# A change to a kernel

A Trainium2 kernel in Tile. Each change is traced through the code before it is run; then its result is given, and at the end why.

## The reference

~~~python
import jax, jax.numpy as jnp
from jax import lax
import numpy as np
D_MODEL = 1024
BATCH = 1
SEQ = 1024
DEPTH = 1
D_MIX = D_MODEL
D_A = D_MIX // 2
D_B = D_MIX - D_A
HEAD_DIM = 64
N_GROUPS_A = D_A // HEAD_DIM
N_GROUPS_B = D_B // HEAD_DIM
K_SHORT = 3
K_CONFORMER = 31
K_FFN = 3
D_FF = 2816
D_IN = 3 * D_A + 2 * D_B
RMS_EPS = 1e-6
LN_EPS = 1e-5
kernel_name = "hybrid_shortconv_conformer_convffn_block"
def rmsnorm(x, g):
    xf = x.astype(jnp.float32)
    y = xf * lax.rsqrt(jnp.mean(xf * xf, axis=-1, keepdims=True) + RMS_EPS)
    return (y * g.astype(jnp.float32)).astype(x.dtype)
def layernorm(x, g, b):
    xf = x.astype(jnp.float32)
    mu = jnp.mean(xf, axis=-1, keepdims=True)
    var = jnp.mean(jnp.square(xf - mu), axis=-1, keepdims=True)
    y = (xf - mu) * lax.rsqrt(var + LN_EPS)
    return (y * g.astype(jnp.float32) + b.astype(jnp.float32)).astype(x.dtype)
def dwconv(x, w):
    k, c = w.shape
    rhs = w[:, None, :].astype(x.dtype)
    return lax.conv_general_dilated(
        x, rhs, window_strides=(1,), padding=[(k // 2, k // 2)],
        dimension_numbers=("NWC", "WIO", "NWC"), feature_group_count=c)
def setup_inputs(seed: int = 0) -> dict:
    key = jax.random.key(seed)
    ks = jax.random.split(key, 16)
    f32 = jnp.float32
    def nrm(k, shape, scale):
        return jax.random.normal(k, shape, f32) * scale
    return {
        "x": jax.random.normal(ks[0], (BATCH, SEQ, D_MODEL), f32),
        "norm_mix_g": 1.0 + nrm(ks[1], (DEPTH, D_MODEL), 0.05),
        "w_in": nrm(ks[2], (DEPTH, D_MODEL, D_IN), D_MODEL ** -0.5),
        "conv_a_w": nrm(ks[3], (DEPTH, K_SHORT, D_A), K_SHORT ** -0.5),
        "conv_b_w": nrm(ks[4], (DEPTH, K_CONFORMER, D_B), K_CONFORMER ** -0.5),
        "conv_b_b": nrm(ks[5], (DEPTH, D_B), 0.02),
        "ln_b_g": 1.0 + nrm(ks[6], (DEPTH, D_B), 0.05),
        "ln_b_b": nrm(ks[7], (DEPTH, D_B), 0.02),
        "w_out": nrm(ks[8], (DEPTH, D_MIX, D_MODEL), D_MIX ** -0.5),
        "norm_ffn_g": 1.0 + nrm(ks[9], (DEPTH, D_MODEL), 0.05),
        "w_gate": nrm(ks[10], (DEPTH, D_MODEL, D_FF), D_MODEL ** -0.5),
        "w_up": nrm(ks[11], (DEPTH, D_MODEL, D_FF), D_MODEL ** -0.5),
        "conv_ffn_w": nrm(ks[12], (DEPTH, K_FFN, D_FF), K_FFN ** -0.5),
        "w_down": nrm(ks[13], (DEPTH, D_FF, D_MODEL), D_FF ** -0.5),
        "norm_final_g": 1.0 + nrm(ks[14], (D_MODEL,), 0.05),
    }
def reference(x, norm_mix_g, w_in, conv_a_w, conv_b_w, conv_b_b, ln_b_g, ln_b_b,
              w_out, norm_ffn_g, w_gate, w_up, conv_ffn_w, w_down, norm_final_g):
    for l in range(DEPTH):
        h = rmsnorm(x, norm_mix_g[l])
        z = jnp.einsum("bsd,de->bse", h, w_in[l])
        a_h, a_bg, a_cg, b_val, b_gate = jnp.split(
            z, [D_A, 2 * D_A, 3 * D_A, 3 * D_A + D_B], axis=-1)
        y_a = a_bg * dwconv(a_cg * a_h, conv_a_w[l])
        u = b_val * jax.nn.sigmoid(b_gate)
        u = dwconv(u, conv_b_w[l]) + conv_b_b[l].astype(u.dtype)
        y_b = jax.nn.silu(layernorm(u, ln_b_g[l], ln_b_b[l]))
        y = jnp.concatenate([y_a, y_b], axis=-1)
        x = x + jnp.einsum("bse,ed->bsd", y, w_out[l])
        h = rmsnorm(x, norm_ffn_g[l])
        g = dwconv(jnp.einsum("bsd,df->bsf", h, w_gate[l]), conv_ffn_w[l])
        v = jnp.einsum("bsd,df->bsf", h, w_up[l])
        x = x + jnp.einsum("bsf,fd->bsd", jax.nn.silu(g) * v, w_down[l])
    return rmsnorm(x, norm_final_g)
_drawn_inputs = setup_inputs
def setup_inputs(seed=0):
    import zlib
    import numpy as np
    out = dict(_drawn_inputs(seed))
    spreads = {}
    factors = {'conv_b_b': 4.19, 'ln_b_b': 7.642}
    for name, (base, spread) in spreads.items():
        noise = np.random.default_rng([zlib.crc32(name.encode()), seed]).standard_normal(out[name].shape)
        drawn = base * np.exp(spread * noise) if base else spread * noise
        out[name] = __import__('jax').numpy.asarray(drawn.astype(out[name].dtype))
    for name, factor in factors.items():
        out[name] = (out[name] * factor).astype(out[name].dtype)
    return out
~~~

## The kernel

This version passes the check below.

~~~python
from contextlib import ExitStack
import concourse.bass as bass
import concourse.tile as tile
from concourse import mybir
from concourse._compat import with_exitstack
F32 = mybir.dt.float32
F32R = mybir.dt.float32r
AF = mybir.ActivationFunctionType
ALU = mybir.AluOpType
PSUM = bass.MemoryType.PSUM
P = 128
S = 1024
H = 512
D = 1024
KD = D // P
D_A = 512
NJ = D_A // P
NCT = 2560 // P
NF = 2816 // P
KC = 31
RMS_EPS = 1e-6
LN_EPS = 1e-5
CHUNKS = [3] * 6 + [4]
STARTS = [sum(CHUNKS[:i]) for i in range(len(CHUNKS))]
UPAD = 16
UW = S + 2 * UPAD
G_MIX, G_FFN, G_FIN = 0, 8, 16
W_A = 24
W_B = W_A + 3 * NJ
B_B = W_B + KC * NJ
LN_G = B_B + NJ
LN_B = LN_G + NJ
W_F = LN_B + NJ
NCONST = W_F + 3 * NF
@with_exitstack
def block_kernel(ctx: ExitStack, tc, xT, win, wout, wgate, wup, wdown, consts, outT):
    nc = tc.nc
    cpool = ctx.enter_context(tc.tile_pool(name="const", bufs=1))
    apool = ctx.enter_context(tc.tile_pool(name="arena", bufs=1))
    wraw = ctx.enter_context(tc.tile_pool(name="wraw", bufs=2))
    wspl = ctx.enter_context(tc.tile_pool(name="wspl", bufs=3))
    tmp = ctx.enter_context(tc.tile_pool(name="tmp", bufs=5))
    accp = ctx.enter_context(tc.tile_pool(name="accp", bufs=1))
    ps = ctx.enter_context(tc.tile_pool(name="ps", bufs=3, space=PSUM))
    psm = ctx.enter_context(tc.tile_pool(name="psm", bufs=2, space=PSUM))
    cst = cpool.tile([P, NCONST], F32, name="cst")
    ones = cpool.tile([P, P], F32, name="ones")
    eps_r = cpool.tile([P, 1], F32, name="eps_r")
    eps_l = cpool.tile([P, 1], F32, name="eps_l")
    R = [apool.tile([P, 8, H], F32R, name=f"r{i}") for i in range(6)]
    u = apool.tile([P, NJ * UW], F32, name="u")
    c = apool.tile([P, NJ * S], F32, name="c")
    rr = apool.tile([P, 2 * S], F32, name="rr")
    xa = apool.tile([P, 3 * S], F32, name="xa")
    h1 = [(R[0], R[1]), (R[2], R[3])]
    yA = [R[4], R[5]]
    yB = [R[0], R[1]]
    h2 = [(R[2], R[3]), (R[0], R[4])]
    ring = []
    for b in (R[5], R[1]):
        v = b.rearrange("p a t -> p (a t)").rearrange("p (s z t) -> p s z t", s=2, z=2)
        ring += [v[:, s] for s in range(2)]
    xs = [c.rearrange("p (k t) -> p k t", t=H), u[:, : 8 * H].rearrange("p (k t) -> p k t", t=H)]
    xr = [xa[:, i * S : i * S + S] for i in range(3)]
    xr += [rr[:, i * S : i * S + S] for i in range(2)]
    xr += [u[:, i * UW : i * UW + S] for i in range(3)]
    r1, rsq = rr[:, :S], rr[:, S:]
    r2 = c[:, :S]
    def f32(ap):
        return ap.bitcast(F32)
    def col(i):
        return cst[:, i : i + 1]
    def half(ap, h):
        return ap[:, h * H : h * H + H]
    def scratch(name):
        return tmp.tile([P, S], F32, tag="t", name=name)
    def psum():
        return ps.tile([P, S], F32, tag="mm", name="mm")
    def urgent():
        return tc.high_priority(offset=3000)
    order = []
    for j in range(NJ):
        order += [("in", 16 + j), ("in", 12 + j)]
    for j in range(NJ):
        order += [("in", j), ("in", 8 + j), ("in", 4 + j)]
    N_IN = len(order)
    order += [("out", 0, dp) for dp in range(4)]
    order += 2 * [("out", 1, dp) for dp in range(4)]
    N_OUT = len(order)
    ffn_idx, down_idx = {}, {}
    def add_ff(f):
        ffn_idx[f] = (len(order), len(order) + 1)
        order.extend([("g", f), ("u", f)])
    add_ff(0)
    for ci, n in enumerate(CHUNKS):
        last = ci == len(CHUNKS) - 1
        for f in range(STARTS[ci] + 1, STARTS[ci] + n):
            add_ff(f)
        if not last:
            add_ff(STARTS[ci + 1])
        for rep in range(2 if last else 1):
            for dp in range(4):
                down_idx[(ci, rep, dp)] = len(order)
                order.append(("d", STARTS[ci], n, dp))
    def w_src(key):
        if key[0] == "in":
            return win[key[1]]
        if key[0] == "out":
            return wout[key[1], key[2]]
        if key[0] == "d":
            return wdown[key[3], :, key[1] : key[1] + key[2]]
        return (wgate if key[0] == "g" else wup)[key[1]]
    prepped = {}
    def prep(idx):
        key = order[idx]
        down = key[0] == "d"
        n = key[2] * 256 if down else D
        raw = wraw.tile([P, D], F32, tag="raw", name=f"raw{idx}")
        hi = wspl.tile([P, D], F32R, tag="whi", name=f"whi{idx}")
        lo = wspl.tile([P, D], F32R, tag="wlo", name=f"wlo{idx}")
        eng = nc.gpsimd if 2 <= idx < N_OUT else nc.vector
        src = w_src(key)
        dst = raw[:, :n]
        if down:
            nc.sync.dma_start(dst.rearrange("p (f c) -> p f c", c=256), src)
        else:
            nc.sync.dma_start(dst, src)
        nc.scalar.activation(hi[:, :n], dst, AF.Copy)
        eng.tensor_tensor(out=lo[:, :n], in0=dst, in1=f32(hi[:, :n]), op=ALU.subtract)
        pat = "p (f c m) -> p f c m" if down else "p (k m) -> p k m"
        kw = dict(c=2, m=P) if down else dict(m=P)
        prepped[idx] = tuple(t[:, :n].rearrange(pat, **kw) for t in (hi, lo))
    nprep = [0]
    def get(idx, ahead=2):
        while nprep[0] <= min(idx + ahead, len(order) - 1):
            prep(nprep[0])
            nprep[0] += 1
        return prepped[idx]
    def mm3(out, whi, wlo, hi, lo, first, last):
        nc.tensor.matmul(out, whi, hi, start=first, stop=False)
        nc.tensor.matmul(out, whi, lo, start=False, stop=False)
        nc.tensor.matmul(out, wlo, hi, start=False, stop=last)
    def mm_half(pt, w, acts, h):
        for k in range(KD):
            mm3(half(pt, h), w[0][:, k, :], w[1][:, k, :], *acts(h, k), k == 0, k == KD - 1)
    def mm_both(outs, ws, acts):
        n = len(ws)
        for k, (wh, wl) in enumerate(ws):
            a = [acts(h, k) for h in range(2)]
            for w, z, s0, s1 in ((wh, 0, k == 0, False), (wh, 1, False, False), (wl, 0, False, k == n - 1)):
                for h in range(2):
                    nc.tensor.matmul(outs[h], w, a[h][z], start=s0, stop=s1)
    def mm_tile(idx, acts):
        whi, wlo = get(idx)
        pt = psum()
        mm_both([half(pt, 0), half(pt, 1)], [(whi[:, k, :], wlo[:, k, :]) for k in range(KD)], acts)
        return pt
    def mean_rstd(parts, out, eps, n):
        m = psm.tile([P, H], F32, tag="sm", name="mean")
        for i, a in enumerate(parts):
            nc.tensor.matmul(m, ones, a, start=i == 0, stop=i == len(parts) - 1)
        st = scratch("std")
        nc.scalar.activation(st[:, :H], m, AF.Sqrt, bias=eps, scale=1.0 / n)
        nc.vector.reciprocal(out, st[:, :H])
    def a1(h, k):
        return h1[h][0][:, k, :], h1[h][1][:, k, :]
    def a2(h, k):
        return h2[h][0][:, k, :], h2[h][1][:, k, :]
    nc.vector.memset(eps_r, RMS_EPS)
    nc.vector.memset(eps_l, LN_EPS)
    nc.vector.memset(ones, 1.0)
    warm = cpool.tile([P, 1], F32, name="warm")
    nc.scalar.activation(warm, eps_r, AF.Sqrt)
    nc.sync.dma_start(xs[0][:, 0, :], xT[0, :, 0])
    nc.gpsimd.dma_start(cst, consts)
    def load_h1(h, k):
        hi, lo = h1[h]
        x = xs[h][:, k, :]
        nc.scalar.activation(hi[:, k, :], x, AF.Copy, scale=col(G_MIX + k))
        nc.vector.scalar_tensor_tensor(lo[:, k, :], x, col(G_MIX + k), f32(hi[:, k, :]), ALU.mult, ALU.subtract)
    acc1 = [None, None]
    def sq_h1(h, k):
        x = xs[h][:, k, :]
        if k == 0:
            acc1[h] = scratch(f"acc{h}")
            nc.gpsimd.tensor_tensor(out=acc1[h][:, :H], in0=x, in1=x, op=ALU.mult)
        else:
            sq = scratch("sq")
            nc.scalar.activation(sq[:, :H], x, AF.Square)
            nc.gpsimd.tensor_tensor(out=acc1[h][:, :H], in0=acc1[h][:, :H], in1=sq[:, :H], op=ALU.add)
    def stat_h1(h):
        r = half(r1, h)
        mean_rstd([acc1[h][:, :H]], r, eps_r, D)
        nc.gpsimd.tensor_tensor(out=half(rsq, h), in0=r, in1=r, op=ALU.mult)
    w0 = get(0, 0)
    nc.sync.dma_start(xs[0][:, 1, :], xT[0, :, 1])
    for q in range(1, 4):
        nc.sync.dma_start(xs[0][:, 2 * q : 2 * q + 2, :], xT[0, :, 2 * q : 2 * q + 2])
    for k in range(KD):
        load_h1(0, k)
    w1 = get(1, 0)
    for q in range(2):
        nc.sync.dma_start(xs[1][:, 4 * q : 4 * q + 4, :], xT[1, :, 4 * q : 4 * q + 4])
    pg, pv = psum(), psum()
    mm_half(pg, w0, a1, 0)
    mm_half(pv, w1, a1, 0)
    for k in range(KD):
        sq_h1(0, k)
    for k in range(KD):
        load_h1(1, k)
    stat_h1(0)
    for k in range(KD):
        sq_h1(1, k)
    mm_half(pg, w0, a1, 1)
    mm_half(pv, w1, a1, 1)
    stat_h1(1)
    def uj(j, a, n):
        return u[:, j * UW + a : j * UW + a + n]
    def b_tile(j, pg, pv):
        g = scratch(f"g{j}")
        with urgent():
            nc.vector.tensor_tensor(out=g, in0=pg, in1=r1, op=ALU.mult)
            nc.scalar.activation(g, g, AF.Sigmoid)
            nc.gpsimd.tensor_tensor(out=g, in0=g, in1=r1, op=ALU.mult)
            nc.gpsimd.memset(uj(j, 0, UPAD), 0.0)
            nc.gpsimd.memset(uj(j, UPAD + S, UPAD), 0.0)
            nc.vector.tensor_tensor(out=uj(j, UPAD, S), in0=pv, in1=g, op=ALU.mult)
    def conv_b(j, h):
        acc = psm.tile([P, H], F32, tag="sm", name="cv")
        fin = half(c[:, j * S : j * S + S], h)
        for k in range(KC):
            src = uj(j, UPAD + h * H + k - KC // 2, H)
            w = col(W_B + j * KC + k)
            if k == 0:
                nc.vector.tensor_scalar(acc, src, w, col(B_B + j), op0=ALU.mult, op1=ALU.add)
            else:
                nc.vector.scalar_tensor_tensor(fin if k == KC - 1 else acc, src, w, acc, ALU.mult, ALU.add)
            yield
    def run(*gens):
        gens = list(gens)
        while gens:
            for g in list(gens):
                if next(g, 0) == 0:
                    gens.remove(g)
    def late():
        return tc.high_priority(offset=-LATE)
    LATE = 1200
    for j in range(NJ):
        if j:
            pg = mm_tile(2 * j, a1)
            pv = mm_tile(2 * j + 1, a1)
        b_tile(j, pg, pv)
        if j < NJ - 1:
            with late():
                run(conv_b(j, 0), conv_b(j, 1))
    with late():
        run(conv_b(3, 0))
    def split(y, hi, lo, lo_eng):
        nc.scalar.activation(hi, y, AF.Copy)
        lo_eng.tensor_tensor(out=lo, in0=y, in1=f32(hi), op=ALU.subtract)
    for j in range(NJ):
        base = 2 * NJ + 3 * j
        ph = mm_tile(base, a1)
        m = scratch(f"m{j}")
        y = scratch(f"y{j}")
        with urgent():
            nc.scalar.activation(m, ph, AF.Copy)
        pc = mm_tile(base + 1, a1)
        with urgent():
            nc.vector.tensor_tensor(out=m, in0=pc, in1=m, op=ALU.mult)
            nc.gpsimd.tensor_tensor(out=m, in0=m, in1=rsq, op=ALU.mult)
            nc.scalar.activation(y, m, AF.Copy, scale=col(W_A + 3 * j + 1))
            nc.vector.scalar_tensor_tensor(y[:, 1:], m[:, : S - 1], col(W_A + 3 * j), y[:, 1:], ALU.mult, ALU.add)
            nc.vector.scalar_tensor_tensor(y[:, : S - 1], m[:, 1:], col(W_A + 3 * j + 2), y[:, : S - 1], ALU.mult, ALU.add)
            nc.gpsimd.tensor_tensor(out=y, in0=y, in1=r1, op=ALU.mult)
        pb = mm_tile(base + 2, a1)
        with urgent():
            nc.vector.tensor_tensor(out=y, in0=pb, in1=y, op=ALU.mult)
            for h in range(2):
                split(half(y, h), yA[h][:, j, :], yA[h][:, NJ + j, :], nc.gpsimd)
    def layernorm(h):
        cc = [half(c[:, j * S : j * S + S], h) for j in range(NJ)]
        s = scratch("ln_s")
        nc.vector.tensor_tensor(out=s[:, :H], in0=cc[0], in1=cc[1], op=ALU.add)
        nc.vector.tensor_tensor(out=s[:, :H], in0=s[:, :H], in1=cc[2], op=ALU.add)
        nc.vector.tensor_tensor(out=s[:, :H], in0=s[:, :H], in1=cc[3], op=ALU.add)
        m = psm.tile([P, H], F32, tag="sm", name="mu")
        nc.tensor.matmul(m, ones, s[:, :H], start=True, stop=True)
        q = scratch("ln_q")
        for j in range(NJ):
            nc.vector.scalar_tensor_tensor(cc[j], m, -1.0 / D_A, cc[j], ALU.mult, ALU.add)
            if j < 2:
                nc.scalar.activation(half(q, j), cc[j], AF.Square)
            else:
                nc.scalar.activation(s[:, :H] if j == 2 else s[:, H:], cc[j], AF.Square)
        nc.vector.tensor_tensor(out=q, in0=q, in1=s, op=ALU.add)
        nc.vector.tensor_tensor(out=half(q, 0), in0=half(q, 0), in1=half(q, 1), op=ALU.add)
        mean_rstd([half(q, 0)], half(q, 1), eps_l, D_A)
        for j in range(NJ):
            nc.vector.tensor_tensor(out=cc[j], in0=cc[j], in1=half(q, 1), op=ALU.mult)
            nc.scalar.activation(cc[j], cc[j], AF.Silu, scale=col(LN_G + j), bias=col(LN_B + j))
            split(cc[j], yB[h][:, j, :], yB[h][:, NJ + j, :], nc.gpsimd)
    def ya(h, k):
        return yA[h][:, k, :], yA[h][:, NJ + k, :]
    def yb(h, k):
        return yB[h][:, k, :], yB[h][:, NJ + k, :]
    for dp in range(4):
        whi, wlo = (t.rearrange("p (e k) m -> p e k m", e=2) for t in get(N_IN + dp))
        for e in range(2):
            dt = 2 * dp + e
            for h in range(2):
                nc.sync.dma_start(half(xr[dt], h), xT[h, :, dt])
            pt = psum()
            mm_both([half(pt, 0), half(pt, 1)], [(whi[:, e, k, :], wlo[:, e, k, :]) for k in range(NJ)], ya)
            with urgent():
                nc.vector.tensor_tensor(out=xr[dt], in0=pt, in1=xr[dt], op=ALU.add)
    layernorm(0)
    with late():
        run(conv_b(3, 1))
    layernorm(1)
    for h in range(2):
        acc = accp.tile([P, H], F32, tag="acc", name=f"acc2{h}")
        for dp in range(4):
            whi, wlo = (t.rearrange("p (e k) m -> p e k m", e=2) for t in get(N_IN + 4 + 4 * h + dp))
            pt = psum()
            for e in range(2):
                dt = 2 * dp + e
                for k in range(NJ):
                    mm3(half(pt, e), whi[:, e, k, :], wlo[:, e, k, :], *yb(h, k), k == 0, k == NJ - 1)
                x = half(xr[dt], h)
                hi, lo = h2[h][0][:, dt, :], h2[h][1][:, dt, :]
                nc.vector.tensor_tensor(out=x, in0=half(pt, e), in1=x, op=ALU.add)
                nc.scalar.activation(hi, x, AF.Copy, scale=col(G_FFN + dt))
                nc.vector.scalar_tensor_tensor(lo, x, col(G_FFN + dt), f32(hi), ALU.mult, ALU.subtract)
                if dt == 0:
                    nc.scalar.activation(acc, x, AF.Square)
                else:
                    sq = scratch("sq")
                    nc.scalar.activation(sq[:, :H], x, AF.Square)
                    if dt < 7:
                        nc.gpsimd.tensor_tensor(out=acc, in0=acc, in1=sq[:, :H], op=ALU.add)
        mean_rstd([acc, sq[:, :H]], half(r2, h), eps_r, D)
    def ff(f):
        pg = mm_tile(ffn_idx[f][0], a2)
        g, cc, v = scratch("g"), scratch("cc"), scratch("v")
        w = W_F + 3 * f
        nc.vector.tensor_tensor(out=g, in0=pg, in1=r2, op=ALU.mult)
        nc.scalar.activation(cc, g, AF.Copy, scale=col(w + 1))
        nc.vector.scalar_tensor_tensor(cc[:, 1:], g[:, : S - 1], col(w), cc[:, 1:], ALU.mult, ALU.add)
        nc.vector.scalar_tensor_tensor(cc[:, : S - 1], g[:, 1:], col(w + 2), cc[:, : S - 1], ALU.mult, ALU.add)
        nc.scalar.activation(cc, cc, AF.Silu)
        pu = mm_tile(ffn_idx[f][1], a2)
        nc.vector.tensor_tensor(out=v, in0=pu, in1=r2, op=ALU.mult)
        nc.vector.tensor_tensor(out=cc, in0=v, in1=cc, op=ALU.mult)
        sl = ring[f % 4]
        split(cc, sl[:, 0, :], sl[:, 1, :], nc.vector)
    def down(ci):
        n, f0 = CHUNKS[ci], STARTS[ci]
        for dp in range(4):
            whi, wlo = get(down_idx[(ci, 0, dp)])
            for e in range(2):
                x = xr[2 * dp + e]
                pt = psum()
                ws = [(whi[:, i, e, :], wlo[:, i, e, :]) for i in range(n)]
                mm_both([half(pt, 0), half(pt, 1)], ws, lambda h, k: [half(ring[(f0 + k) % 4][:, z, :], h) for z in range(2)])
                nc.vector.tensor_tensor(out=x, in0=pt, in1=x, op=ALU.add)
    def down_last(ci, h):
        n, f0 = CHUNKS[ci], STARTS[ci]
        acc = accp.tile([P, H], F32, tag="acc", name=f"acc3{h}")
        pts, ws = {}, {}
        def mms(dt, fs):
            for i in fs:
                sl = ring[(f0 + i) % 4]
                whi, wlo = ws[dt // 2]
                mm3(half(pts[dt // 2], dt % 2), whi[:, i, dt % 2, :], wlo[:, i, dt % 2, :], half(sl[:, 0, :], h), half(sl[:, 1, :], h), i == 0, i == n - 1)
        def finish(dt):
            x = half(xr[dt], h)
            nc.vector.tensor_tensor(out=x, in0=half(pts[dt // 2], dt % 2), in1=x, op=ALU.add)
            if dt == 0:
                nc.scalar.activation(acc, x, AF.Square)
            else:
                sq = scratch("sq")
                nc.scalar.activation(sq[:, :H], x, AF.Square)
                if dt == 7:
                    return sq
                nc.vector.tensor_tensor(out=acc, in0=acc, in1=sq[:, :H], op=ALU.add)
        for dp in range(4):
            if dp < 3:
                ws[dp] = get(down_idx[(ci, h, dp)], 2 if h else 2 - dp)
                pts[dp] = psum()
                for e in range(2):
                    mms(2 * dp + e, range(n - 1) if h == 0 else range(n))
                    if h:
                        finish(2 * dp + e)
        if h == 0:
            for dt in range(6):
                mms(dt, [n - 1])
                finish(dt)
        ws[3] = get(down_idx[(ci, h, 3)])
        pts[3] = psum()
        for e in range(2):
            mms(6 + e, range(n))
            sq = finish(6 + e)
        r = half(r2, h)
        mean_rstd([acc, sq[:, :H]], r, eps_r, D)
        for dt in range(KD):
            o = scratch("o")
            nc.vector.scalar_tensor_tensor(o[:, :H], half(xr[dt], h), col(G_FIN + dt), r, ALU.mult, ALU.mult)
            (nc.sync if dt % 2 else nc.scalar).dma_start(outT[dt, :, h * H : h * H + H], o[:, :H])
    ff(0)
    for ci, n in enumerate(CHUNKS):
        for f in range(STARTS[ci] + 1, STARTS[ci] + n):
            ff(f)
        if ci + 1 < len(CHUNKS):
            ff(STARTS[ci + 1])
            down(ci)
        else:
            down_last(ci, 0)
            down_last(ci, 1)
def kernel(**inputs):
    import numpy as np
    import concourse.bacc as bacc
    from concourse.bass_utils import run_bass_kernel_spmd
    a = {k: np.asarray(v) for k, v in inputs.items()}
    def cols(w, n):
        return w.reshape(KD, P, n, P).transpose(2, 1, 0, 3).reshape(n, P, D)
    def per(v, n):
        return v.reshape(n, P).T
    def taps(w, n):
        return w.reshape(-1, n, P).transpose(2, 1, 0).reshape(P, -1)
    arrays = {
        "xT": a["x"][0].T.reshape(KD, P, 2, H).transpose(2, 1, 0, 3),
        "win": cols(a["w_in"][0], NCT),
        "wout": a["w_out"][0].reshape(2, NJ, P, 4, 2, P).transpose(0, 3, 2, 4, 1, 5).reshape(2, 4, P, D),
        "wgate": cols(a["w_gate"][0], NF),
        "wup": cols(a["w_up"][0], NF),
        "wdown": a["w_down"][0].reshape(NF, P, 4, 256).transpose(2, 1, 0, 3),
        "consts": np.concatenate(
            [
                per(a["norm_mix_g"][0], KD),
                per(a["norm_ffn_g"][0], KD),
                per(a["norm_final_g"], KD),
                taps(a["conv_a_w"][0], NJ),
                taps(a["conv_b_w"][0], NJ),
                per(a["conv_b_b"][0], NJ),
                per(a["ln_b_g"][0], NJ),
                per(a["ln_b_b"][0], NJ),
                taps(a["conv_ffn_w"][0], NF),
            ],
            axis=1,
        ),
    }
    arrays = {k: np.ascontiguousarray(v) for k, v in arrays.items()}
    nc = bacc.Bacc("TRN2", target_bir_lowering=False, num_devices=1)
    args = [nc.dram_tensor(k, v.shape, F32, kind="ExternalInput").ap() for k, v in arrays.items()]
    out = nc.dram_tensor("outT", (KD, P, S), F32, kind="ExternalOutput").ap()
    with tile.TileContext(nc) as tc:
        block_kernel(tc, *args, out)
    r = run_bass_kernel_spmd(nc, [arrays], core_ids=[0])
    y = r.results[0]["outT"].reshape(D, S).T
    return np.ascontiguousarray(y)[None]
~~~

## The check

Each version is built for the chip and then run in the instruction-level simulator with its race detector on. The run must end, and the outputs must be finite and agree with the reference within bounds. A version can fail by a data race, a semaphore race, a deadlock, NaN or inf, wrong values, a read of memory that it has not written, or a refusal by the build. The simulator fills memory that was never written with NaN and refuses most reads of bytes that still belong to an earlier tile. Tile gives a tile its slot at its first write; tiles of one tag take their slots in the order in which the code first writes them, while other ready work may be reordered; a deadlock over slots is found when the kernel is built. The race detector takes semaphore waits and drains, with what follows from them, as order. Queue order serves between TensorE's matmuls and transposes, except in the row-tile case below; on another engine it does not order a compute instruction's write after an earlier compute instruction's read, whatever the distance. It also counts as data races, when nothing orders them, two engines on one PSUM bank and 32-partition quadrant, reads included; two matmuls from different row tiles of one tiling mode into one bank and quadrant; and two Pool instructions in which different Q7 cores both read or both write the same 16 partitions, the cores being counted from each operand's start partition. A wait on an engine's compute instruction covers its earlier compute instructions. Most reads of SBUF or PSUM bytes last written under another tensor's name are refused, padding included.

## Change 1, to the kernel above

~~~diff
--- before.py
+++ after.py
@@ -23,6 +23,7 @@
 CHUNKS = [3] * 6 + [4]
 STARTS = [sum(CHUNKS[:i]) for i in range(len(CHUNKS))]
 UPAD = 16
+WB, TB = 4, 5
 UW = S + 2 * UPAD
 G_MIX, G_FFN, G_FIN = 0, 8, 16
 W_A = 24
@@ -38,20 +39,21 @@
     cpool = ctx.enter_context(tc.tile_pool(name="const", bufs=1))
     apool = ctx.enter_context(tc.tile_pool(name="arena", bufs=1))
     wraw = ctx.enter_context(tc.tile_pool(name="wraw", bufs=2))
-    wspl = ctx.enter_context(tc.tile_pool(name="wspl", bufs=3))
-    tmp = ctx.enter_context(tc.tile_pool(name="tmp", bufs=5))
+    wspl = ctx.enter_context(tc.tile_pool(name="wspl", bufs=WB))
+    tmp = ctx.enter_context(tc.tile_pool(name="tmp", bufs=TB))
     accp = ctx.enter_context(tc.tile_pool(name="accp", bufs=1))
+    stp = ctx.enter_context(tc.tile_pool(name="stp", bufs=1))
     ps = ctx.enter_context(tc.tile_pool(name="ps", bufs=3, space=PSUM))
     psm = ctx.enter_context(tc.tile_pool(name="psm", bufs=2, space=PSUM))
     cst = cpool.tile([P, NCONST], F32, name="cst")
     ones = cpool.tile([P, P], F32, name="ones")
+    ones_r = cpool.tile([P, P], F32R, name="ones_r")
     eps_r = cpool.tile([P, 1], F32, name="eps_r")
     eps_l = cpool.tile([P, 1], F32, name="eps_l")
     R = [apool.tile([P, 8, H], F32R, name=f"r{i}") for i in range(6)]
     u = apool.tile([P, NJ * UW], F32, name="u")
     c = apool.tile([P, NJ * S], F32, name="c")
     rr = apool.tile([P, 2 * S], F32, name="rr")
-    xa = apool.tile([P, 3 * S], F32, name="xa")
     h1 = [(R[0], R[1]), (R[2], R[3])]
     yA = [R[4], R[5]]
     yB = [R[0], R[1]]
@@ -61,13 +63,17 @@
         v = b.rearrange("p a t -> p (a t)").rearrange("p (s z t) -> p s z t", s=2, z=2)
         ring += [v[:, s] for s in range(2)]
     xs = [c.rearrange("p (k t) -> p k t", t=H), u[:, : 8 * H].rearrange("p (k t) -> p k t", t=H)]
-    xr = [xa[:, i * S : i * S + S] for i in range(3)]
-    xr += [rr[:, i * S : i * S + S] for i in range(2)]
-    xr += [u[:, i * UW : i * UW + S] for i in range(3)]
+    ub = [u[:, i * UW : i * UW + S] for i in range(NJ)]
+    cb = [c[:, i * S : i * S + S] for i in range(NJ)]
+    xr = ub[:2] + cb + ub[2:]
     r1, rsq = rr[:, :S], rr[:, S:]
-    r2 = c[:, :S]
+    r2 = r1
     def f32(ap):
         return ap.bitcast(F32)
+    def pool(out, a, b, op):
+        nc.gpsimd.tensor_tensor(out=out, in0=a, in1=b, op=op)
+    def minus(eng, out, a, b):
+        eng.tensor_tensor(out=out, in0=a, in1=b, op=ALU.subtract)
     def col(i):
         return cst[:, i : i + 1]
     def half(ap, h):
@@ -84,8 +90,7 @@
     for j in range(NJ):
         order += [("in", j), ("in", 8 + j), ("in", 4 + j)]
     N_IN = len(order)
-    order += [("out", 0, dp) for dp in range(4)]
-    order += 2 * [("out", 1, dp) for dp in range(4)]
+    order += 2 * [("out", dt) for dt in range(KD)]
     N_OUT = len(order)
     ffn_idx, down_idx = {}, {}
     def add_ff(f):
@@ -106,12 +111,12 @@
         if key[0] == "in":
             return win[key[1]]
         if key[0] == "out":
-            return wout[key[1], key[2]]
+            return wout[key[1]]
         if key[0] == "d":
             return wdown[key[3], :, key[1] : key[1] + key[2]]
         return (wgate if key[0] == "g" else wup)[key[1]]
     prepped = {}
-    def prep(idx):
+    def prep(idx, pieces=None, queue=None):
         key = order[idx]
         down = key[0] == "d"
         n = key[2] * 256 if down else D
@@ -120,16 +125,21 @@
         lo = wspl.tile([P, D], F32R, tag="wlo", name=f"wlo{idx}")
         eng = nc.gpsimd if 2 <= idx < N_OUT else nc.vector
         src = w_src(key)
-        dst = raw[:, :n]
-        if down:
-            nc.sync.dma_start(dst.rearrange("p (f c) -> p f c", c=256), src)
-        else:
-            nc.sync.dma_start(dst, src)
-        nc.scalar.activation(hi[:, :n], dst, AF.Copy)
-        eng.tensor_tensor(out=lo[:, :n], in0=dst, in1=f32(hi[:, :n]), op=ALU.subtract)
         pat = "p (f c m) -> p f c m" if down else "p (k m) -> p k m"
         kw = dict(c=2, m=P) if down else dict(m=P)
         prepped[idx] = tuple(t[:, :n].rearrange(pat, **kw) for t in (hi, lo))
+        def load(a, b):
+            if down:
+                nc.sync.dma_start(raw[:, :n].rearrange("p (f c) -> p f c", c=256), src)
+            else:
+                (queue or nc.sync).dma_start(raw[:, a:b], src[:, a:b])
+        def split_w(a, b):
+            nc.scalar.activation(hi[:, a:b], raw[:, a:b], AF.Copy)
+            minus(eng, lo[:, a:b], raw[:, a:b], f32(hi[:, a:b]))
+        if pieces is None:
+            load(0, n)
+            split_w(0, n)
+        return load, split_w
     nprep = [0]
     def get(idx, ahead=2):
         while nprep[0] <= min(idx + ahead, len(order) - 1):
@@ -155,13 +165,18 @@
         pt = psum()
         mm_both([half(pt, 0), half(pt, 1)], [(whi[:, k, :], wlo[:, k, :]) for k in range(KD)], acts)
         return pt
-    def mean_rstd(parts, out, eps, n):
-        m = psm.tile([P, H], F32, tag="sm", name="mean")
-        for i, a in enumerate(parts):
-            nc.tensor.matmul(m, ones, a, start=i == 0, stop=i == len(parts) - 1)
-        st = scratch("std")
-        nc.scalar.activation(st[:, :H], m, AF.Sqrt, bias=eps, scale=1.0 / n)
-        nc.vector.reciprocal(out, st[:, :H])
+    def total(a, eng):
+        m = psm.tile([P, H], F32, tag="sm", name="total")
+        st = stp.tile([P, S], F32R, tag="st", name="st")
+        hi, lo = st[:, :H], st[:, H:]
+        nc.scalar.activation(hi, a, AF.Copy)
+        minus(eng, lo, a, f32(hi))
+        nc.tensor.matmul(m, ones_r, hi, start=True, stop=False)
+        nc.tensor.matmul(m, ones_r, lo, start=False, stop=True)
+        return m
+    def rstd(m, std, out, eps, n):
+        nc.scalar.activation(std, m, AF.Sqrt, bias=eps, scale=1.0 / n)
+        nc.vector.reciprocal(out, std)
     def a1(h, k):
         return h1[h][0][:, k, :], h1[h][1][:, k, :]
     def a2(h, k):
@@ -169,70 +184,79 @@
     nc.vector.memset(eps_r, RMS_EPS)
     nc.vector.memset(eps_l, LN_EPS)
     nc.vector.memset(ones, 1.0)
+    nc.vector.memset(ones_r.bitcast(F32), 1.0)
     warm = cpool.tile([P, 1], F32, name="warm")
     nc.scalar.activation(warm, eps_r, AF.Sqrt)
-    nc.sync.dma_start(xs[0][:, 0, :], xT[0, :, 0])
-    nc.gpsimd.dma_start(cst, consts)
+    nc.scalar.dma_start(cst, consts)
     def load_h1(h, k):
         hi, lo = h1[h]
         x = xs[h][:, k, :]
         nc.scalar.activation(hi[:, k, :], x, AF.Copy, scale=col(G_MIX + k))
         nc.vector.scalar_tensor_tensor(lo[:, k, :], x, col(G_MIX + k), f32(hi[:, k, :]), ALU.mult, ALU.subtract)
-    acc1 = [None, None]
+    acc1 = [accp.tile([P, H], F32, tag=f"acc{h}", name=f"acc1{h}") for h in range(2)]
     def sq_h1(h, k):
         x = xs[h][:, k, :]
         if k == 0:
-            acc1[h] = scratch(f"acc{h}")
-            nc.gpsimd.tensor_tensor(out=acc1[h][:, :H], in0=x, in1=x, op=ALU.mult)
+            nc.scalar.activation(acc1[h], x, AF.Square)
         else:
             sq = scratch("sq")
             nc.scalar.activation(sq[:, :H], x, AF.Square)
-            nc.gpsimd.tensor_tensor(out=acc1[h][:, :H], in0=acc1[h][:, :H], in1=sq[:, :H], op=ALU.add)
+            eng = nc.gpsimd if h else nc.vector
+            eng.tensor_tensor(out=acc1[h], in0=acc1[h], in1=sq[:, :H], op=ALU.add)
     def stat_h1(h):
         r = half(r1, h)
-        mean_rstd([acc1[h][:, :H]], r, eps_r, D)
-        nc.gpsimd.tensor_tensor(out=half(rsq, h), in0=r, in1=r, op=ALU.mult)
-    w0 = get(0, 0)
-    nc.sync.dma_start(xs[0][:, 1, :], xT[0, :, 1])
-    for q in range(1, 4):
-        nc.sync.dma_start(xs[0][:, 2 * q : 2 * q + 2, :], xT[0, :, 2 * q : 2 * q + 2])
-    for k in range(KD):
-        load_h1(0, k)
-    w1 = get(1, 0)
+        std = scratch("std")[:, :H]
+        rstd(total(acc1[h], nc.vector), std, r, eps_r, D)
+        pool(half(rsq, h), r, r, ALU.mult)
+    first = [prep(i, 2, nc.scalar) for i in range(2)]
+    nprep[0] = 2
+    for a, b in ((0, 2), (2, 8)):
+        for load, _ in first:
+            load(a * P, b * P)
+    for a, b in ((0, 1), (1, 2), (2, 4), (4, 6), (6, 8)):
+        nc.sync.dma_start(xs[0][:, a:b, :], xT[0, :, a:b])
     for q in range(2):
         nc.sync.dma_start(xs[1][:, 4 * q : 4 * q + 4, :], xT[1, :, 4 * q : 4 * q + 4])
+    w01 = [prepped[i] for i in range(2)]
     pg, pv = psum(), psum()
-    mm_half(pg, w0, a1, 0)
-    mm_half(pv, w1, a1, 0)
-    for k in range(KD):
-        sq_h1(0, k)
-    for k in range(KD):
-        load_h1(1, k)
-    stat_h1(0)
-    for k in range(KD):
-        sq_h1(1, k)
-    mm_half(pg, w0, a1, 1)
-    mm_half(pv, w1, a1, 1)
-    stat_h1(1)
+    for h in range(2):
+        for k in range(KD):
+            if h == 0 and k == 0:
+                for _, split_w in first:
+                    split_w(0, 2 * P)
+            if h == 0 and k == 2:
+                for _, split_w in first:
+                    split_w(2 * P, D)
+            load_h1(h, k)
+            for pt, w in zip((pg, pv), w01):
+                mm3(half(pt, h), w[0][:, k, :], w[1][:, k, :], *a1(h, k), k == 0, k == KD - 1)
+            sq_h1(h, k)
+        stat_h1(h)
     def uj(j, a, n):
         return u[:, j * UW + a : j * UW + a + n]
-    def b_tile(j, pg, pv):
-        g = scratch(f"g{j}")
+    def b_tile(j, pg, pv, a, n):
+        g = scratch(f"g{j}")[:, a : a + n]
+        r = r1[:, a : a + n]
         with urgent():
-            nc.vector.tensor_tensor(out=g, in0=pg, in1=r1, op=ALU.mult)
+            nc.vector.tensor_tensor(out=g, in0=pg[:, a : a + n], in1=r, op=ALU.mult)
             nc.scalar.activation(g, g, AF.Sigmoid)
-            nc.gpsimd.tensor_tensor(out=g, in0=g, in1=r1, op=ALU.mult)
-            nc.gpsimd.memset(uj(j, 0, UPAD), 0.0)
-            nc.gpsimd.memset(uj(j, UPAD + S, UPAD), 0.0)
-            nc.vector.tensor_tensor(out=uj(j, UPAD, S), in0=pv, in1=g, op=ALU.mult)
-    def conv_b(j, h):
-        acc = psm.tile([P, H], F32, tag="sm", name="cv")
-        fin = half(c[:, j * S : j * S + S], h)
+            pool(g, g, r, ALU.mult)
+            nc.vector.tensor_tensor(out=uj(j, UPAD + a, n), in0=pv[:, a : a + n], in1=g, op=ALU.mult)
+    for j in range(NJ):
+        nc.gpsimd.memset(uj(j, 0, UPAD), 0.0)
+        nc.gpsimd.memset(uj(j, UPAD + S, UPAD), 0.0)
+    def conv_b(j, h, dve=True):
+        fin = half(cb[j], h)
+        acc = psm.tile([P, H], F32, tag="sm", name="cv") if dve else fin
         for k in range(KC):
             src = uj(j, UPAD + h * H + k - KC // 2, H)
             w = col(W_B + j * KC + k)
             if k == 0:
-                nc.vector.tensor_scalar(acc, src, w, col(B_B + j), op0=ALU.mult, op1=ALU.add)
+                nc.scalar.activation(acc, src, AF.Identity, scale=w, bias=col(B_B + j))
+            elif not dve:
+                t = accp.tile([P, H], F32, tag=f"acc{k % 2}", name="tap")
+                nc.scalar.activation(t, src, AF.Copy, scale=w)
+                pool(acc, acc, t, ALU.add)
             else:
                 nc.vector.scalar_tensor_tensor(fin if k == KC - 1 else acc, src, w, acc, ALU.mult, ALU.add)
             yield
@@ -249,15 +273,23 @@
         if j:
             pg = mm_tile(2 * j, a1)
             pv = mm_tile(2 * j + 1, a1)
-        b_tile(j, pg, pv)
-        if j < NJ - 1:
-            with late():
-                run(conv_b(j, 0), conv_b(j, 1))
-    with late():
-        run(conv_b(3, 0))
+            b_tile(j, pg, pv, 0, S)
+        else:
+            b_tile(0, pg, pv, 0, H)
+            b_tile(0, pg, pv, H, H)
+        with late():
+            if j == 0:
+                run(conv_b(0, 0), conv_b(0, 1))
+            if j == 2:
+                run(conv_b(1, 0), conv_b(2, 0))
+            if j == 3:
+                run(conv_b(3, 0), conv_b(2, 1))
+                run(conv_b(3, 1))
+            if j == 1:
+                run(conv_b(1, 1, False))
     def split(y, hi, lo, lo_eng):
         nc.scalar.activation(hi, y, AF.Copy)
-        lo_eng.tensor_tensor(out=lo, in0=y, in1=f32(hi), op=ALU.subtract)
+        minus(lo_eng, lo, y, f32(hi))
     for j in range(NJ):
         base = 2 * NJ + 3 * j
         ph = mm_tile(base, a1)
@@ -268,80 +300,93 @@
         pc = mm_tile(base + 1, a1)
         with urgent():
             nc.vector.tensor_tensor(out=m, in0=pc, in1=m, op=ALU.mult)
-            nc.gpsimd.tensor_tensor(out=m, in0=m, in1=rsq, op=ALU.mult)
+            pool(m, m, rsq, ALU.mult)
             nc.scalar.activation(y, m, AF.Copy, scale=col(W_A + 3 * j + 1))
             nc.vector.scalar_tensor_tensor(y[:, 1:], m[:, : S - 1], col(W_A + 3 * j), y[:, 1:], ALU.mult, ALU.add)
             nc.vector.scalar_tensor_tensor(y[:, : S - 1], m[:, 1:], col(W_A + 3 * j + 2), y[:, : S - 1], ALU.mult, ALU.add)
-            nc.gpsimd.tensor_tensor(out=y, in0=y, in1=r1, op=ALU.mult)
+            pool(y, y, r1, ALU.mult)
         pb = mm_tile(base + 2, a1)
         with urgent():
             nc.vector.tensor_tensor(out=y, in0=pb, in1=y, op=ALU.mult)
             for h in range(2):
                 split(half(y, h), yA[h][:, j, :], yA[h][:, NJ + j, :], nc.gpsimd)
     def layernorm(h):
-        cc = [half(c[:, j * S : j * S + S], h) for j in range(NJ)]
-        s = scratch("ln_s")
-        nc.vector.tensor_tensor(out=s[:, :H], in0=cc[0], in1=cc[1], op=ALU.add)
-        nc.vector.tensor_tensor(out=s[:, :H], in0=s[:, :H], in1=cc[2], op=ALU.add)
-        nc.vector.tensor_tensor(out=s[:, :H], in0=s[:, :H], in1=cc[3], op=ALU.add)
-        m = psm.tile([P, H], F32, tag="sm", name="mu")
-        nc.tensor.matmul(m, ones, s[:, :H], start=True, stop=True)
-        q = scratch("ln_q")
+        cc = [half(cb[j], h) for j in range(NJ)]
+        s, std = half(ub[2 * h], 0), half(ub[2 * h], 1)
+        q, r = half(ub[2 * h + 1], 0), half(ub[2 * h + 1], 1)
+        nc.vector.tensor_tensor(out=s, in0=cc[0], in1=cc[1], op=ALU.add)
+        nc.vector.tensor_tensor(out=s, in0=s, in1=cc[2], op=ALU.add)
+        nc.vector.tensor_tensor(out=s, in0=s, in1=cc[3], op=ALU.add)
+        m = total(s, nc.vector)
         for j in range(NJ):
             nc.vector.scalar_tensor_tensor(cc[j], m, -1.0 / D_A, cc[j], ALU.mult, ALU.add)
-            if j < 2:
-                nc.scalar.activation(half(q, j), cc[j], AF.Square)
+            nc.scalar.activation(q if j == 0 else s, cc[j], AF.Square)
+            if j:
+                nc.vector.tensor_tensor(out=q, in0=q, in1=s, op=ALU.add)
+        rstd(total(q, nc.vector), std, r, eps_l, D_A)
+        for j in range(NJ):
+            nc.vector.tensor_tensor(out=cc[j], in0=cc[j], in1=r, op=ALU.mult)
+            nc.scalar.activation(cc[j], cc[j], AF.Silu, scale=col(LN_G + j), bias=col(LN_B + j))
+            split(cc[j], yB[h][:, j, :], yB[h][:, NJ + j, :], nc.vector)
+    def y_of(h, k):
+        t, j = (yA, k) if k < NJ else (yB, k - NJ)
+        return t[h][:, j, :], t[h][:, NJ + j, :]
+    def out_mm(pt, e, w, h, ks):
+        for k in ks:
+            mm3(half(pt, e), w[0][:, k, :], w[1][:, k, :], *y_of(h, k), k == 0, k == KD - 1)
+    r2_parts = []
+    def out_done(pt, dt, h, acc):
+        x = half(xr[dt], h)
+        hi, lo = h2[h][0][:, dt, :], h2[h][1][:, dt, :]
+        with urgent():
+            nc.vector.tensor_tensor(out=x, in0=half(pt, dt % 2), in1=x, op=ALU.add)
+            nc.scalar.activation(hi, x, AF.Copy, scale=col(G_FFN + dt))
+            nc.vector.scalar_tensor_tensor(lo, x, col(G_FFN + dt), f32(hi), ALU.mult, ALU.subtract)
+        if dt == 0:
+            nc.scalar.activation(acc, x, AF.Square)
+        else:
+            sq = scratch("sq")
+            nc.scalar.activation(sq[:, :H], x, AF.Square)
+            if h == 0:
+                pool(acc, acc, sq[:, :H], ALU.add)
             else:
-                nc.scalar.activation(s[:, :H] if j == 2 else s[:, H:], cc[j], AF.Square)
-        nc.vector.tensor_tensor(out=q, in0=q, in1=s, op=ALU.add)
-        nc.vector.tensor_tensor(out=half(q, 0), in0=half(q, 0), in1=half(q, 1), op=ALU.add)
-        mean_rstd([half(q, 0)], half(q, 1), eps_l, D_A)
-        for j in range(NJ):
-            nc.vector.tensor_tensor(out=cc[j], in0=cc[j], in1=half(q, 1), op=ALU.mult)
-            nc.scalar.activation(cc[j], cc[j], AF.Silu, scale=col(LN_G + j), bias=col(LN_B + j))
-            split(cc[j], yB[h][:, j, :], yB[h][:, NJ + j, :], nc.gpsimd)
-    def ya(h, k):
-        return yA[h][:, k, :], yA[h][:, NJ + k, :]
-    def yb(h, k):
-        return yB[h][:, k, :], yB[h][:, NJ + k, :]
-    for dp in range(4):
-        whi, wlo = (t.rearrange("p (e k) m -> p e k m", e=2) for t in get(N_IN + dp))
-        for e in range(2):
-            dt = 2 * dp + e
+                nc.vector.tensor_tensor(out=acc, in0=acc, in1=sq[:, :H], op=ALU.add)
+    HEAD = 4
+    for h in range(2):
+        acc = accp.tile([P, H], F32, tag=f"acc{h}", name=f"acc2{h}")
+        pts, ws = {}, {}
+        def start(dt):
+            ws[dt] = get(N_IN + 8 * h + dt, 0 if h == 0 and dt < HEAD else 2)
+            if dt % 2 == 0:
+                pts[dt // 2] = psum()
+        head = HEAD if h == 0 else 0
+        for dt in range(head):
+            start(dt)
+            out_mm(pts[dt // 2], dt % 2, ws[dt], h, range(NJ - 1))
+        if h == 0:
+            with urgent():
+                layernorm(0)
+            layernorm(1)
+        for dt in range(KD):
+            nc.sync.dma_start(half(xr[dt], h), xT[h, :, dt])
+            if dt >= head:
+                start(dt)
+            out_mm(pts[dt // 2], dt % 2, ws[dt], h, range(NJ - 1 if dt < head else 0, KD))
+            out_done(pts[dt // 2], dt, h, acc)
+        r2_parts.append(acc)
+    def stat_r2(h):
+        std = scratch("std")[:, :H]
+        rstd(total(r2_parts[h], nc.vector), std, half(r2, h), eps_r, D)
+    def ff(f):
+        if f:
+            pg = mm_tile(ffn_idx[f][0], a2)
+        else:
+            w = get(ffn_idx[0][0])
+            pg = psum()
             for h in range(2):
-                nc.sync.dma_start(half(xr[dt], h), xT[h, :, dt])
-            pt = psum()
-            mm_both([half(pt, 0), half(pt, 1)], [(whi[:, e, k, :], wlo[:, e, k, :]) for k in range(NJ)], ya)
-            with urgent():
-                nc.vector.tensor_tensor(out=xr[dt], in0=pt, in1=xr[dt], op=ALU.add)
-    layernorm(0)
-    with late():
-        run(conv_b(3, 1))
-    layernorm(1)
-    for h in range(2):
-        acc = accp.tile([P, H], F32, tag="acc", name=f"acc2{h}")
-        for dp in range(4):
-            whi, wlo = (t.rearrange("p (e k) m -> p e k m", e=2) for t in get(N_IN + 4 + 4 * h + dp))
-            pt = psum()
-            for e in range(2):
-                dt = 2 * dp + e
-                for k in range(NJ):
-                    mm3(half(pt, e), whi[:, e, k, :], wlo[:, e, k, :], *yb(h, k), k == 0, k == NJ - 1)
-                x = half(xr[dt], h)
-                hi, lo = h2[h][0][:, dt, :], h2[h][1][:, dt, :]
-                nc.vector.tensor_tensor(out=x, in0=half(pt, e), in1=x, op=ALU.add)
-                nc.scalar.activation(hi, x, AF.Copy, scale=col(G_FFN + dt))
-                nc.vector.scalar_tensor_tensor(lo, x, col(G_FFN + dt), f32(hi), ALU.mult, ALU.subtract)
-                if dt == 0:
-                    nc.scalar.activation(acc, x, AF.Square)
-                else:
-                    sq = scratch("sq")
-                    nc.scalar.activation(sq[:, :H], x, AF.Square)
-                    if dt < 7:
-                        nc.gpsimd.tensor_tensor(out=acc, in0=acc, in1=sq[:, :H], op=ALU.add)
-        mean_rstd([acc, sq[:, :H]], half(r2, h), eps_r, D)
-    def ff(f):
-        pg = mm_tile(ffn_idx[f][0], a2)
+                mm_half(pg, w, a2, h)
+            stat_r2(0)
+            stat_r2(1)
         g, cc, v = scratch("g"), scratch("cc"), scratch("v")
         w = W_F + 3 * f
         nc.vector.tensor_tensor(out=g, in0=pg, in1=r2, op=ALU.mult)
@@ -366,7 +411,7 @@
                 nc.vector.tensor_tensor(out=x, in0=pt, in1=x, op=ALU.add)
     def down_last(ci, h):
         n, f0 = CHUNKS[ci], STARTS[ci]
-        acc = accp.tile([P, H], F32, tag="acc", name=f"acc3{h}")
+        acc = accp.tile([P, H], F32, tag=f"acc{h}", name=f"acc3{h}")
         pts, ws = {}, {}
         def mms(dt, fs):
             for i in fs:
@@ -402,11 +447,22 @@
             mms(6 + e, range(n))
             sq = finish(6 + e)
         r = half(r2, h)
-        mean_rstd([acc, sq[:, :H]], r, eps_r, D)
-        for dt in range(KD):
-            o = scratch("o")
-            nc.vector.scalar_tensor_tensor(o[:, :H], half(xr[dt], h), col(G_FIN + dt), r, ALU.mult, ALU.mult)
-            (nc.sync if dt % 2 else nc.scalar).dma_start(outT[dt, :, h * H : h * H + H], o[:, :H])
+        std = scratch("std")[:, :H]
+        if h == 0:
+            nc.vector.tensor_tensor(out=acc, in0=acc, in1=sq[:, :H], op=ALU.add)
+            m = total(acc, nc.vector)
+        else:
+            m = psm.tile([P, H], F32, tag="sm", name="total")
+            nc.tensor.matmul(m, ones, acc, start=True, stop=False)
+            nc.tensor.matmul(m, ones, sq[:, :H], start=False, stop=True)
+        rstd(m, std, r, eps_r, D)
+        with ExitStack() as st:
+            if h == 0:
+                st.enter_context(tc.high_priority(offset=-3000))
+            for dt in range(KD):
+                o = scratch("o")
+                nc.vector.scalar_tensor_tensor(o[:, :H], half(xr[dt], h), col(G_FIN + dt), r, ALU.mult, ALU.mult)
+                (nc.sync if dt % 2 else nc.scalar).dma_start(outT[dt, :, h * H : h * H + H], o[:, :H])
     ff(0)
     for ci, n in enumerate(CHUNKS):
         for f in range(STARTS[ci] + 1, STARTS[ci] + n):
@@ -431,7 +487,7 @@
     arrays = {
         "xT": a["x"][0].T.reshape(KD, P, 2, H).transpose(2, 1, 0, 3),
         "win": cols(a["w_in"][0], NCT),
-        "wout": a["w_out"][0].reshape(2, NJ, P, 4, 2, P).transpose(0, 3, 2, 4, 1, 5).reshape(2, 4, P, D),
+        "wout": cols(a["w_out"][0], KD),
         "wgate": cols(a["w_gate"][0], NF),
         "wup": cols(a["w_up"][0], NF),
         "wdown": a["w_down"][0].reshape(NF, P, 4, 256).transpose(2, 1, 0, 3),
@@ -454,7 +510,7 @@
     nc = bacc.Bacc("TRN2", target_bir_lowering=False, num_devices=1)
     args = [nc.dram_tensor(k, v.shape, F32, kind="ExternalInput").ap() for k, v in arrays.items()]
     out = nc.dram_tensor("outT", (KD, P, S), F32, kind="ExternalOutput").ap()
-    with tile.TileContext(nc) as tc:
+    with tile.TileContext(nc, schedule_with_timeline_sim=True) as tc:
         block_kernel(tc, *args, out)
     r = run_bass_kernel_spmd(nc, [arrays], core_ids=[0])
     y = r.results[0]["outT"].reshape(D, S).T
~~~

### Trace

1. Hunks in order.
   - `WB=4`, `TB=5`; `wspl` goes from 3 to 4 bufs. `stp` is new. `ones_r` is an F32R constant. `xa` goes.
   - `xr = ub[:2] + cb + ub[2:]`, and `r2 = r1`.
   - `pool` and `minus` are helpers. `order` has sixteen ("out", dt) entries, and `wout` is repacked by `cols`.
   - `prep` may load and split in pieces.
   - `mean_rstd` becomes `total` (an hi/lo F32R sum) plus `rstd`.
   - Start: `cst` and the first weights go on the scalar queue. Load, matmul and square are merged per k. `acc1` lives in `accp` tags acc0/acc1.
   - `b_tile` takes column ranges; pad memsets move out; `conv_b` starts on ScalarE and gains an SBUF form using acc0/acc1.
   - `layernorm` scratch lies in u. The output projection accumulates A and B in one group, with a head of 4.
   - `stat_r2` moves into `ff(0)`; `down_last` has a new tail; the scheduler gets a flag.

2. SBUF bytes per partition.
   - R is 6 x 16384 = 98304, u 16896, c 16384, rr 8192: 139776.
   - `wraw` 8192, `wspl` 2 tags x 4 x 4096 = 32768, `tmp` 20480, `accp` 2 x 2048 = 4096, `stp` 4096: 209408.
   - Constants: NCONST is 238, so 952 pads to 960; `ones` and `ones_r` 1024; three small tiles at 32 give 96. The sum is 211488.
   - The limit is about 208 KiB (about 212,800), so about 1.3 KB remains. PSUM is 3 x 2 + 2 = 8 banks. It fits.

3. First trips of the start. Are weight columns read before they are split? `split_w(0, 2 * P)` precedes k=0 and covers k=0,1; `split_w(2 * P, D)` precedes k=2. Both pieces of `raw` are loaded earlier in code. `nprep[0] = 2` makes `get(2)` prepare 2, 3, 4; the slot for 4 is that of 0, whose matmuls are already in code. The groups of `pg` and `pv` sit in four separate banks, each with one start, so no start clears another's bits.

4. `u` before the convolutions. xs[1] fills u[0:4096], read by `load_h1(1, k)` and `sq_h1(1, k)`. Pads are memset after that in code and bodies are written by `b_tile`. The widest read, h=1, k=30, is 16+512+15 = 543 to 1055, inside 1056. `b_tile(0, ...)` writes columns 16–527 and 528–1039 before `conv_b(0, *)` in code. Those bytes all have a writer under u.

5. Convolution coverage: j=0 gives (0,0),(0,1); j=1 gives (1,1); j=2 gives (1,0),(2,0); j=3 gives (3,0),(2,1),(3,1). All eight occur. The SBUF form sets `acc = fin`, so GpSimd reads and writes only SBUF; PSUM, which the Trainium skill bars to it, is untouched. The PSUM form's first write is ScalarE in F32, legal there, and VectorE then has one PSUM input. All Pool operands start at partition 0, so cores keep their own partitions.

6. Slots, as a deadlock question.
   - acc0/acc1: `acc1`, then taps alternating by k, then acc2, then acc3. Each tap is freed by its add, which needs nothing later.
   - `sm`: at most two conv accumulators interleave; each finishes without a third. `layernorm` holds m through the centring, and `total(q)`, which comes after it, takes a free slot.
   - `st` with one buffer: the two matmuls free it before the next `total`, and neither needs a later `st`.
   - `tmp`: in `down_last(ci, 0)` the eight low-priority o tiles precede the next half's sq in tag order. Each o needs only xr, r and its output DMA, so they drain. No cycle appears.

7. Output projection. The head takes dt 0–3: k=0..2 into two `ps` tiles, four banks, and four `whi`/`wlo` slots, exactly WB (indices 20–23, ahead 0). `layernorm` uses only `psm`. Then dt=0 continues with k=3..7, with stop at 7 and no second start in that bank. dt=4 takes the third `ps` tile, prepares 24–26, and waits for slots freed by finished dt. dt=6 reuses `pts[0]` after both `out_done`. Could the vector read of one half meet PE writing the other? Halves are 2 KiB, hence different banks.

8. Aliases.
   - Layer norm 0 scratches ub0, ub1 and layer norm 1 ub2, ub3, after every convolution in code.
   - The loads of xr come after both calls: xr[2] half 0 is cb0 half 0, already split into yB; xr[6] half 0 is s of layer norm 1, already consumed.
   - `out_done` h=0 writes R2, R3 (old h1[1]); h=1 writes R0, R4, whose readers (yB[0], yA[0]) are all h=0 matmuls. h=1 reads R5 and R1, untouched until `ring` in `ff(0)`.
   - r1's last reader is the A branch; `stat_r2` writes it afterwards. Tile tracks each overlap.

9. Values. `cols(w_out, 8)` gives [dt][p, k, m], with k<4 for branch A, matching `y_of`. In `layernorm`, q takes the first square and adds three more, and s is overwritten only after `total(s)` has split it. `total` keeps hi plus lo, so precision stays. At the end h=0 adds the eighth square into acc; h=1 sums two matmuls in F32. Values agree with the reference.

10. Operand legality. `total` multiplies `ones_r` (F32R) by F32R hi and lo. hi and lo are written as F32R. `ones_r` is written by `nc.vector.memset(ones_r.bitcast(F32), 1.0)`, an F32 write read as F32R. Would the build demand a rounded producer? The Trainium skill does not say; 1.0 is exact and the bytes belong to the same tensor. The point stays open on the printed lines. Identity with column scale and bias is an ordinary affine activation. The scheduler flag's code is not printed.

11. Weighing. No certain fault was found. The riskiest accesses are `ones_r`, written as F32, and the reuse of u and c as residual storage; the latter is closed by code order, `layernorm(1)` before `nc.sync.dma_start(half(xr[dt], h), ...)`. A build refusal over `ones_r` is the main remaining possibility, then slot order under the new scheduler. The forecast is that it passes.

Verdict before the run: it passes the check (chance of passing: 72 in 100).

### Result

The version passed the check.

## Why change 1 passed

A near version gave wrong values:

~~~text
output 0 (1, 1024, 1024): relative error 6.891e-01 (under 2e-2 is asked for); farthest at (0, 275, 138): 11.640125274658203 for -1.807803750038147
~~~

From that version to this one:

~~~diff
--- before.py
+++ after.py
@@ -357,5 +357,4 @@
         pts, ws = {}, {}
         def start(dt):
-            nc.sync.dma_start(half(xr[dt], h), xT[h, :, dt])
             ws[dt] = get(N_IN + 8 * h + dt, 0 if h == 0 and dt < HEAD else 2)
             if dt % 2 == 0:
@@ -370,4 +369,5 @@
             layernorm(1)
         for dt in range(KD):
+            nc.sync.dma_start(half(xr[dt], h), xT[h, :, dt])
             if dt >= head:
                 start(dt)
~~~

The riskiest part is that `xr = ub[:2] + cb + ub[2:]` places the residual in u and c, which `layernorm` still uses: `cc` is `half(cb[j], h)`, and for h=0 `s` is `half(ub[0], 0)` and `q` is `half(ub[1], 0)`. The passing version issues `nc.sync.dma_start(half(xr[dt], h), xT[h, :, dt])` inside `for dt in range(KD)`, after both `layernorm` calls in code, so every load lands on finished bytes.

The near version kept that line in `start(dt)`, which the head calls for dt 0 to 3 before `layernorm(0)`. Tile preserves code order between overlapping accesses to one tile when at least one is a write, so nothing raced. The loads of xr[2] and xr[3] replaced cb[0] and cb[1] of half 0 before the norm read them, and the norm then wrote `s` and `q` over xr[0] and xr[1].

The farthest element, sequence 275 and channel 138, is half 0 and dt 1: xr[1], whose bytes held `q`, a sum of squares. That this wrong residual is the main part of 11.64 is likely, though the spoiled norm and the other three blocks also feed that element; the message names no line.

In the kernel before change 1 the loads also preceded `layernorm`, but `xr` lay in `xa`, `rr` and the first three blocks of `u`, and the norm took its scratch from `tmp`. The deciding rule is Tile's: accesses to overlapping bytes of one tile, at least one of them a write, keep the order in which the code writes them.

On a chip. No chip run of this version is shown, and a pass in the simulator leaves that open.

The trace in hindsight. The forecast was right. Step 8 decided it: it paired xr[2] with cb0 and xr[6] with `s` of the second norm, and noted that the loads come after both calls; step 11 quoted the very line that the near version moves. It did not list xr[0] and xr[1] against `s` and `q` of `layernorm(0)`, though it placed that scratch in ub0 and ub1. The pass settles step 10's doubt for this build: the `ones_r.bitcast(F32)` memset is accepted. It also ends the doubt about slot order under the scheduler flag, whose code is not printed.

To carry over. When a change moves a residual or load target into buffers that a later stage still uses as input or scratch, list each aliased slice by half and index, and check that every load whose data is still needed after that stage stands after that stage's last use in code.
